# A change to a kernel

A Trainium2 kernel in raw Bass. Each change is traced through the code before it is run; then its result is given, and at the end why.

## The inputs

From the reference program:

~~~python
D_MODEL = 1024
BATCH = 1
SEQ = 2048
DEPTH = 1
DEC_BATCH = 8
DEC_SEQ = 8
PAST_LEN = 4096
PAGE_SIZE = 128
HEAD_DIM = 64
N_HEADS = D_MODEL // HEAD_DIM
SWA_HEADS = N_HEADS // 2
GDN_HEADS = N_HEADS - SWA_HEADS
SWA_KV_HEADS = 2
GQA_GROUP = SWA_HEADS // SWA_KV_HEADS
WINDOW = 128
ATTN_SCALE = HEAD_DIM ** -0.5
GDN_DK = HEAD_DIM
GDN_DV = HEAD_DIM
CONV_W = 4
GDN_CHUNK = 64
N_GROUPS = 8
EXPERTS_PER_GROUP = 8
N_EXPERTS = N_GROUPS * EXPERTS_PER_GROUP
TOP_K_IN_GROUP = 2
D_EXPERT = D_MODEL // 4
MOE_BLOCK = 128
EPS = 1e-6
SWA_Q = SWA_HEADS * HEAD_DIM
SWA_KV = SWA_KV_HEADS * HEAD_DIM
GDN_QK = GDN_HEADS * GDN_DK
GDN_V = GDN_HEADS * GDN_DV
GDN_CONV_CH = 2 * GDN_QK + GDN_V
D_MIX = SWA_Q + GDN_V
IN_SPLITS = (SWA_Q,
             SWA_Q + SWA_KV,
             SWA_Q + 2 * SWA_KV,
             SWA_Q + 2 * SWA_KV + GDN_CONV_CH,
             SWA_Q + 2 * SWA_KV + GDN_CONV_CH + GDN_V,
             SWA_Q + 2 * SWA_KV + GDN_CONV_CH + GDN_V + GDN_HEADS)
~~~

The reference program's inputs, by name, type and shape:

~~~text
x_prompt: float32 [1, 2048, 1024]
x_sample: float32 [8, 8, 1024]
cache_swa_k: float32 [1, 8, 128, 2, 64]
cache_swa_v: float32 [1, 8, 128, 2, 64]
state_gdn_conv: float32 [1, 8, 3, 1536]
state_gdn: float32 [1, 8, 8, 64, 64]
norm_mix: float32 [1, 1024]
w_in: float32 [1, 1024, 2832]
swa_sinks: float32 [1, 8]
gdn_conv_w: float32 [1, 4, 1536]
gdn_A_log: float32 [1, 8]
gdn_dt_bias: float32 [1, 8]
gdn_norm_w: float32 [1, 64]
w_out: float32 [1, 1024, 1024]
norm_ffn: float32 [1, 1024]
w_router_group: float32 [1, 1024, 8]
b_router_group: float32 [1, 8]
w_router_expert: float32 [1, 1024, 64]
b_router_expert: float32 [1, 8, 8]
w_exp_gate: float32 [1, 64, 1024, 256]
w_exp_up: float32 [1, 64, 1024, 256]
w_exp_down: float32 [1, 64, 256, 1024]
norm_final: float32 [1024]
~~~

## The kernel

This version passes the check below. Parts that the changes do not touch are left out, as marked.

~~~python
import math
from contextlib import ExitStack
import numpy as np
import concourse.bass as bass
from concourse import mybir
F32 = mybir.dt.float32
I32 = mybir.dt.int32
U32 = mybir.dt.uint32
ALU = mybir.AluOpType
ACT = mybir.ActivationFunctionType
AX = mybir.AxisListType.X
P = 128
D = 1024
SEQ = 2048
NT = SEQ // P
DB, DT = 8, 8
NS = DB * DT
NTOK = SEQ + NS
TILES = NT + 1
# ... lines 20 to 22 left out
W = 128
CW = 4
CC = 3 * H * HD
QKV = H * HD + 2 * KVH * HD
ZAB = H * HD + 2 * H
DIN = QKV + CC + ZAB
KC = D // P
NG, EPG = 8, 8
NE = NG * EPG
NR = NG + NE
DE = D // 4
EPS = 1e-6
ATT = HD ** -0.5
LEVELS = [2, 4, 8, 16, 32, 64]
# ... lines 37 to 44 stand in the diff
    i = np.arange(P)
    c = {}
    c["ident"] = np.eye(P)
    c["upto"] = (i[:, None] <= i[None, :])
    c["after"] = (i[:, None] > i[None, :])
    c["strict"] = (i[:, None] < i[None, :])
    c["pair1"] = (i[:, None] // 2 == i[None, :] // 2) & (i[:, None] < i[None, :])
    same = (i[:, None] // DT == i[None, :] // DT)
    c["s_upto"] = c["upto"] & same
    c["s_after"] = c["after"] & same
    c["s_strict"] = c["strict"] & same
    c["ones"] = np.ones((P, P))
    c["s_same"] = same
    lv = np.zeros((P, len(LEVELS), P // 2))
    for n, s in enumerate(LEVELS):
        e = np.arange(P // 2)
        j = e // s * 2 * s + e % s
        lv[:, n] = (i[:, None] // s == j[None, :] // s + 1)
    c["levels"] = lv.reshape(P, -1)
    c["steps"] = np.stack([(i[:, None] % HD) // z == np.arange(HD)[None, :] // z for z in STEPS], 1).reshape(P, -1)
    c["levels64"] = np.tile(lv[0:P // 2, 0:-1, 0:P // 4], (2, 1, 1)).reshape(P, -1)
    k = np.arange(2 * W)
    qi = W + i
    band = (k[None, :] <= qi[:, None]) & (qi[:, None] - k[None, :] < W)
    c["band"] = np.where(band, 0.0, NEG)
    c["band0"] = np.where(band & (k[None, :] >= W), 0.0, NEG)
    ks = np.arange(W + DT)
    qs = W + i % DT
    c["s_band"] = np.where((ks[None, :] <= qs[:, None]) & (qs[:, None] - ks[None, :] < W), 0.0, NEG)
    c["s_own"] = (i[:, None] // DT == np.arange(DB)[None, :])
    c["qscale"] = np.tile(np.where(np.arange(2 * H) < H, HD ** -0.5, 1.0), (P, 1))
    c["first8"] = np.tile(NG - np.arange(NG), (P, 1))
    c["half"] = np.full((P, 2 * H), -0.5)
    c["tokid"] = (np.arange(TILES)[None, :] * P + i[:, None])
# ... lines 79 to 84 stand in the diff
    return {k: np.ascontiguousarray(v, dtype=np.float32) for k, v in c.items()}
CONST_SHAPES = {k: v.shape for k, v in constants().items()}
class Chain:
    def __init__(self, eng, sem):
        self.eng, self.sem, self.base, self.n = eng, sem, 0, 0
    def at(self, base):
        self.base, self.n = base, 0
    def __call__(self, ins):
        self.n += 1
        ins.then_inc(self.sem, 1)
        self.eng.wait_ge(self.sem, self.base + self.n)
class Phase(ExitStack):
# ... lines 97 to 99 left out
    def sb(self, name, shape, dt=F32):
        return self.enter_context(self.nc.sbuf_tensor(self.prefix + name, shape, dt))
    def psum(self, shape, name="ps"):
        return self.enter_context(self.nc.psum_tensor(self.prefix + name, shape, F32))
    def sem(self, name):
        self.sems.append(self.enter_context(self.nc.semaphore(self.prefix + name)))
        return self.sems[-1]
    def block(self):
        self.push(lambda kind, error, trace: self.clear() if kind is None else None)
        return self.enter_context(self.nc.Block())
    def clear(self):
        with self.nc.Block() as block:
            @block.sync
            def _(sp):
                for sem in self.sems:
                    sp.sem_clear(sem)
def apart(eng, held, value):
    eng.nop(nofuse=True)
    eng.wait_ge(held, value)
def rows(ap, i, n=P):
    return ap[bass.ds(i * P, n), :]
class Count:
    def __init__(self, sem, n=1):
        self.sem, self.n = sem, n
    def after(self, eng, t, k=None):
        if t >= 0:
            eng.wait_ge(self.sem, self.n * t + (self.n if k is None else k))
def project_in(nc, A, S):
    WK, WC, WZ, WV = H * HD, H * HD + KVH * HD, H * HD + KVH * HD + CC, 2 * H * HD + KVH * HD + CC
    WAB = WV + KVH * HD
    ST, SN = 4, SEQ // 4
    JOBS = [("conv", c) for c in (4, 5, 6, 7, 0, 1, 2, 3, 8, 9, 10, 11)] + [("window", m) for m in range(5)]
    JOBS += [(kind, j) for j in range(4) for kind in ("gate", "values")]
    NJ = len(JOBS)
# ... lines 134 to 138 left out
    ON_ACT = [k in ("conv", "values") for k, _ in JOBS]
# ... lines 140 to 142 left out
    with Phase(nc, "p1_") as ctx:
        sb, sem = ctx.sb, ctx.sem
        on = Once(ctx)
        two = range(2)
# ... lines 147 to 170 left out
        ab = sb("ab", [P, TILES, 2 * H])
        log_rate, shift = sb("log_rate", [P, H]), sb("shift", [P, H])
        TH = TILES * H
        room = spread[:].rearrange("p a n -> p (a n)")
        xg, eg, gb = (room[:, at:at + k * TH].rearrange("p (t h) -> p t h", t=TILES)
                      for at, k in ((0, 2), (2 * TH, 2), (4 * TH, 3)))
        zero = sb("zero", [P, P])
        ps = ctx.psum([P, 8, 512])
# ... lines 179 to 189 left out
        win_out, z_out, v_out = ([sem(f"{n}{b}_out") for b in two] for n in ("win", "z", "v"))
        kv_out = [sem(f"kv{b}_out") for b in range(3)]
# ... lines 192 to 197 left out
        MOVES = sum(max(lo, 512 * g) < min(hi, 512 * (g + 1)) for g in range(6) for lo, hi, _, _ in PIECES)
        block = ctx.block()
        def n_rows(t):
            return P if t < NT else NS
        def freed(eng, n):
            if n >= 0:
                before = sum(ON_ACT[i % NJ] for i in range(n + 1))
                if ON_ACT[n % NJ]:
                    eng.wait_ge(freed_act.sem, before)
                else:
                    eng.wait_ge(freed_vec.sem, n + 1 - before)
# ... lines 209 to 211 left out
        def _(sp):
            def load_x(t):
                turned.after(sp, t - 2)
                sp.dma_start(x[t % 2][0:n_rows(t)], rows(xp, t) if t < NT else xs).then_inc(x_in[t % 2], 16)
            load_x(0)
            load_x(1)
            sp.dma_start(gain[:], A["norm_mix"].to_broadcast([P, D])).then_inc(on["consts_in"], 16)
# ... lines 219 to 235 left out
            sp.dma_start(log_rate[:], A["gdn_A_log"].to_broadcast([P, H])).then_inc(on["gates_in"], 16)
            sp.dma_start(shift[:], A["gdn_dt_bias"].to_broadcast([P, H])).then_inc(on["gates_in"], 16)
# ... lines 238 to 241 left out
            sp.wait_ge(on["zeroed"], 1)
            for n in two:
                sp.dma_start(S["ak"][n][:, 0:W], zero[:]).then_inc(on["misc_out"], 16)
            sp.dma_start(S["av"][0:W, :], zero[:]).then_inc(on["misc_out"], 16)
            def store_samples():
                sp.wait_ge(on["us_ready"], 5)
                for g in range(6):
                    r = slice(g % 2 * NS, g % 2 * NS + NS)
                    for lo, hi, name, to in PIECES:
                        a, b = max(lo, 512 * g), min(hi, 512 * (g + 1))
                        if a < b:
                            src = us[r, g // 2, a - 512 * g:b - 512 * g]
                            c = slice(to + a - lo, to + b - lo)
                            dst = conv_s[:, CW - 1:, c] if name == "conv" else rows(S[name], NT, NS)[:, c]
# ... lines 256 to 278 left out
            def spread_roots(s, u):
                for a in two:
                    h = 2 * u + a
                    sp.dma_start(spread[a * HD:(a + 1) * HD],
                                 S["roots"][s, :, h:h + 1, :].rearrange("g o n -> o g n").to_broadcast([HD, 4, SN])
                                 ).then_inc(spread_in.sem, 16)
            for s in range(ST):
                cols = slice(s * SN, (s + 1) * SN)
                for n in range(NJ + 1):
                    if s == ST - 1 and n == BACK_AT:
                        store_samples()
                    if n in TURN_AT:
                        t = 4 * (s + 1) + TURN_AT[n] + 2
                        if t < TILES:
# ... lines 293 to 313 left out
                    if n < NJ and JOBS[n][0] == "gate":
                        t = 4 * s + JOBS[n][1]
                        freed(sp, NJ * s + n)
                        sp.dma_start(rows(S["z"], t), zst[t % 2][:]).then_inc(z_out[t % 2], 16)
# ... lines 318 to 321 left out
                    if n > BACK_AT:
                        k = n - BACK_AT - 1
                        at, tile = 8 * s + k, 4 * s + k % 4
                        col = slice(H * HD, 2 * H * HD) if k < 4 else slice(0, H * HD)
                        if k < 4:
                            back_act.after(sp, 4 * s + k)
                        else:
                            back_vec.after(sp, 4 * s + k - 4)
                        sp.dma_start(rows(S["kv"], tile)[:, col], kvst[at % 3]).then_inc(kv_out[at % 3], 16)
            sp.wait_ge(on["kp_ready"], 1)
            sp.dma_start(S["kp"], kp[:]).then_inc(on["misc_out"], 16)
            sp.dma_start(S["last3"], last3[:]).then_inc(on["misc_out"], 16)
            sp.wait_ge(on["gb_ready"], 3)
            sp.dma_start(S["gb"].rearrange("(n p) c -> p n c", p=P), gb).then_inc(on["gb_out"], 16)
# ... lines 336 to 342 stand in the diff
                                                if win_users(s, m) % 2 == b))
                sp.wait_ge(z_out[b], 16 * NT // 2)
                sp.wait_ge(v_out[b], 16 * NT // 2)
            for b in range(3):
                sp.wait_ge(kv_out[b], 16 * len(range(b, 8 * ST, 3)))
        @block.gpsimd
        def _(pool):
            nc.gpsimd.memset(tails[:], 0.0)
            nc.gpsimd.memset(ab[:], 0.0)
            nc.gpsimd.memset(zero[:], 0.0).then_inc(on["zeroed"], 1)
            pool.wait_ge(on["consts_in"], 80)
            def root(t):
                b, r = t % 2, n_rows(t)
# ... lines 356 to 362 left out
            for s in range(ST):
                for t in range(4 * s + 4, min(4 * s + 8, TILES)):
# ... lines 365 to 368 left out
                nc.gpsimd.tensor_tensor(roots[:], roots[:], half[:, 0:1].to_broadcast([P, SN // 8]), ALU.pow
# ... lines 370 to 374 left out
        def _(act):
            def square(t):
                r = n_rows(t)
# ... lines 378 to 386 left out
            def fill(s, i, c, job):
# ... lines 388 to 391 left out
                else:
                    act.wait_ge(on["zeroed"], 1)
# ... lines 394 to 407 left out
            def values(t, job):
                b = t % 2
                acc_done.after(act, job)
                act.wait_ge(v_out[b], 16 * (t // 2))
                nc.scalar.copy(vst[b][:], ps[:, job % 4, 0:KVH * HD])
                nc.scalar.copy(ab[:, t, :], ps[:, job % 4, KVH * HD:KVH * HD + 2 * H]).then_inc(freed_act.sem, 1)
            def back(s, k):
                at = 8 * s + k
                back_turned.after(act, at)
                act.wait_ge(kv_out[at % 3], 16 * (at // 3))
                if s == ST - 1:
# ... lines 419 to 430 stand in the diff
                evacuate_x(t)
                if t + 2 < 4:
                    square(t + 2)
            for s in range(ST):
                for n in range(NJ + 1):
                    job = NJ * s + n
                    kind, k = JOBS[n] if n < NJ else ("", 0)
                    before, kb = JOBS[n - 1] if n else ("", 0)
                    if n in SQUARE_AT and 4 * s + 4 + SQUARE_AT[n] < TILES:
                        square(4 * s + 4 + SQUARE_AT[n])
                    if n in TURN_AT and 4 * s + 4 + TURN_AT[n] < TILES:
# ... lines 442 to 444 left out
                    if before == "conv":
# ... lines 446 to 452 left out
                    if s == ST - 1 and n in SAMPLE_AT and SAMPLE_AT[n] < 2:
                        g = SAMPLE_AT[n]
                        act.wait_ge(on["sampled"], g + 1)
                        for b in range(3):
                            act.wait_ge(kv_out[b], 16 * len(range(b, 8 * s, 3)))
                        if g == 0:
                            nc.scalar.copy(us[0:NS, 0, :].rearrange("p (m a d) -> p a m d", m=4, a=2),
                                           ps[0:NS, 7, :].rearrange("p (a m d) -> p a m d", m=4, a=2)
                                           ).then_inc(on["us_ready"], 1)
                            nc.scalar.copy(us[NS:P, 0, :], ps[NS:P, 7, :]).then_inc(on["us_ready"], 1)
                        else:
# ... lines 464 to 470 stand in the diff
            nc.scalar.activation(log_rate[:], log_rate[:], ACT.Exp).then_inc(on["rate_ready"], 1)
            act.wait_ge(on["abs_ready"], 1)
            nc.scalar.activation(eg, eg, ACT.Exp, scale=-1.0).then_inc(on["exps_ready"], 1)
            act.wait_ge(on["exps_ready"], 1)
            nc.scalar.activation(eg, eg, ACT.Ln, bias=1.0).then_inc(on["log_ready"], 1)
            act.wait_ge(on["soft_ready"], 1)
            nc.scalar.activation(gb[:, :, H:2 * H], eg[:, :, H:], ACT.Exp, scale=-1.0).then_inc(on["gb_ready"], 1)
        @block.vector
        def _(dve):
            stt = nc.vector.scalar_tensor_tensor
            def norm(t):
                b, r = t % 2, n_rows(t)
# ... lines 483 to 505 left out
            def window(s, m, job):
                b = win_users(s, m) % 2
                acc_done.after(dve, job)
                before = [(r, k) for r in range(ST) for k in range(5) if win_users(r, k) < win_users(s, m)]
                dve.wait_ge(win_out[b], 16 * sum(3 if k == 4 else 1 for r, k in before if win_users(r, k) % 2 == b))
# ... lines 511 to 530 left out
            for s in range(ST):
                for n in range(NJ + 1):
                    job = NJ * s + n
                    kind, k = JOBS[n] if n < NJ else ("", 0)
                    before, kb = JOBS[n - 1] if n else ("", 0)
                    if n in NORM_AT and 4 * s + 4 + NORM_AT[n] < TILES:
                        norm(4 * s + 4 + NORM_AT[n])
                    if n in TURN_AT and 4 * s + 4 + TURN_AT[n] < TILES:
# ... lines 539 to 541 left out
                    if before == "conv":
# ... lines 543 to 567 left out
            nc.vector.tensor_tensor(xg[:, :, 0:H], ab[:, :, 0:H], bc(shift[:], [P, TILES, H], 1), ALU.add
# ... lines 569 to 576 left out
            stt(gb[:, :, 0:H], eg[:, :, 0:H], -1.0, bc(log_rate[:], [P, TILES, H], 1), ALU.mult, ALU.mult
# ... lines 578 to 580 left out
        def _(pe):
            mm, tr = nc.tensor.matmul, nc.tensor.transpose
            def turn(t):
                r = n_rows(t)
# ... lines 585 to 649 left out
            for s in range(ST):
                xt_vec.after(pe, 4 * s + 3)
                xt_act.after(pe, 4 * s + 3)
                for n in range(NJ + 1):
                    job = NJ * s + n
                    if n in TURN_AT and 4 * s + 4 + TURN_AT[n] < TILES:
# ... lines 656 to 678 left out
class Signal:
    def __init__(self, sem, n, ahead=1):
        self.sem, self.n, self.ahead = sem, n, ahead
    def back(self, i, d):
        return self.n * (i + (1 + self.ahead - d))
    def before(self, i):
# ... lines 685 to 687 left out
    def all(self, i):
        return self.back(i, 0)
def bc(ap, shape, axis):
    return ap.unsqueeze(axis).to_broadcast(shape)
def mix_prompt(nc, A, S, O):
    GH = H * HD
    NL = len(STEPS)
    with Phase(nc, "p3_") as ctx:
        sb, sem = ctx.sb, ctx.sem
        on = Once(ctx)
        two = range(2)
# ... lines 699 to 705 left out
        ident, upto, after, pair1, ones = (sb(n, [P, P]) for n in ("ident", "upto", "after", "pair1", "ones"))
# ... lines 707 to 741 left out
        ps = ctx.psum([P, 8, 512], "ps")
# ... lines 743 to 770 left out
        SMALL = [(after, A["c_after"]), (upto, A["c_upto"]), (ones, A["c_ones"]), (ident, A["c_ident"]),
# ... lines 772 to 774 left out
                 (sinks_in, A["swa_sinks"].to_broadcast([P, H])),
# ... lines 776 to 780 left out
        WEIGHTS += [(w_out[:, 4:8], w_delta.rearrange("(c p) n -> p c n", p=P)),
                    (gain, A["norm_ffn"].to_broadcast([P, D])),
# ... lines 783 to 793 left out
        def _(sp):
            def load(dst, src, sem):
                sp.dma_start(dst if isinstance(dst, bass.AP) else dst[:], src).then_inc(sem, 16)
# ... lines 797 to 802 left out
            def load_values(t):
# ... lines 804 to 806 left out
                load(kv[b][:].rearrange("p u h d -> p (u h d)"), rows(S["kv"], t), kv_in[b])
            def load_window(t):
# ... lines 809 to 815 left out
                load(zs[b][:].rearrange("p h d -> p (h d)"), rows(S["z"], t), z_in[b])
# ... lines 817 to 829 left out
            load(x, rows(A["x_prompt"][0], 0), x_in.sem)
            for t in range(2, NT):
# ... lines 832 to 834 left out
                load(x, rows(A["x_prompt"][0], t - 1), x_in.sem)
                load_window(t)
            h_ready.after(sp, NT - 2)
            load(x, rows(A["x_prompt"][0], NT - 1), x_in.sem)
# ... lines 839 to 884 left out
        def _(act):
# ... lines 886 to 967 left out
            def layer_square(t):
                h_ready.after(act, t)
                act.dma_start(rows(S["h"], t), h[:]).then_inc(h_out.sem, 16)
                hr_ready.after(act, t - 1)
                nc.scalar.activation(hsq[:], h[:], ACT.Square, accum_out=hss[:]).then_inc(hsq_ready.sem, 1)
            def turned_hn(t):
                hn_ready.after(act, t)
                act.dma_start(rows(S["hn"], t), hn[:].rearrange("p c q -> p (c q)")).then_inc(hn_out.sem, 16)
# ... lines 976 to 978 left out
            def logits(t):
# ... lines 980 to 983 left out
                act.dma_start(rows(S["logits"], t), lg[:]).then_inc(lg_out.sem, 16)
# ... lines 985 to 1265 left out
        def _(pe):
# ... lines 1267 to 1462 left out
            for n, m in enumerate((upto, after, ones)):
# ... lines 1464 to 1559 left out
def mix_samples(nc, A, S, O):
    GH = H * HD
    R = NS
    KV = KVH * HD
    BP = DB // 2
    with Phase(nc, "p4_") as ctx:
        sb, sem = ctx.sb, ctx.sem
        on = Once(ctx)
# ... lines 1568 to 1573 left out
        ident, upto, after, strict, pair1, ones = (sb(n, [P, P]) for n in
                                                   ("ident", "upto", "after", "strict", "pair1", "ones"))
# ... lines 1576 to 1609 left out
        ps = ctx.psum([P, 8, 512], "ps")
        CONSTS = [(taps[:, t, :], S["conv_s"].rearrange("(b t) n -> b t n", b=DB)[:, t:t + DT, :]) for t in range(CW)]
        CONSTS += [(qkv[:], rows(S["qkv"], NT, R)), (zab[:], rows(S["zab"], NT, R)), (gb[:], rows(S["gb"], NT, R)[:, 0:2 * H]),
# ... lines 1613 to 1615 left out
                   (v_new[:], rows(S["qkv"], NT, R)[:, GH + KV:].rearrange("(b t) c -> t b c", b=DB)),
                   (w_conv[:], A["gdn_conv_w"].to_broadcast([R, CW, CC])),
# ... lines 1618 to 1620 left out
                   (gain[:], A["norm_ffn"].to_broadcast([R, D])),
                   (gain_o[:], A["gdn_norm_w"].unsqueeze(1).to_broadcast([R, H, HD])),
                   (ident[:], A["c_ident"]), (upto[:], A["c_s_upto"]), (after[:], A["c_s_after"]),
                   (strict[:], A["c_s_strict"]), (pair1[:], A["c_pair1"]), (ones[:], A["c_ones"]),
# ... lines 1625 to 1631 left out
        s_rows = rows(S["qkv"], NT, R).rearrange("(b t) c -> b t c", b=DB)
        COPIES = []
        for name, cache, at in (("k", A["cache_swa_k"], GH), ("v", A["cache_swa_v"], GH + KV)):
            new = O[name + "_sample"][0].rearrange("b j h d -> b j (h d)")
            last = S["kp"] if name == "k" else S["av"][SEQ:SEQ + W, :]
            COPIES += [(O[name + "_prompt"][0, 0].rearrange("j h d -> j (h d)"), last),
# ... lines 1638 to 1644 left out
        def _(sp):
# ... lines 1646 to 1662 left out
            sp.dma_start(rows(S["h"], NT, R), h[:]).then_inc(on["stored"], 16)
            sp.wait_ge(on["hn_ready"], 1)
            sp.dma_start(rows(S["hn"], NT, R), hn.rearrange("p c q -> p (c q)")).then_inc(on["stored"], 16)
            sp.wait_ge(on["lg_ready"], 1)
            sp.dma_start(rows(S["logits"], NT, R), lg[:]).then_inc(on["stored"], 16)
# ... lines 1668 to 1752 left out
        def _(dve):
# ... lines 1754 to 1825 left out
            tt(tmp[:], bc(vn[:], [R, H, DB, HD], 2), own_seq[0:R].unsqueeze(1).unsqueeze(3).to_broadcast([R, H, DB, HD]),
# ... lines 1827 to 1850 left out
        def _(pe):
# ... lines 1852 to 1865 left out
            mm(ps[:, 3, 64:64 + DB * H], ones[0:R, :], g_own[:].rearrange("p b h -> p (b h)"), start=True, stop=True
# ... lines 1867 to 1957 left out
            t.then_inc(on["proj_done"], 1)
            pe.wait_ge(on["hn_ready"], 1)
            for c in range(KC):
                t = tr(ps[:, 5, c * R:(c + 1) * R], hn[:, c, :], ident[0:R, 0:R])
            t.then_inc(on["hnt_turned"], 1)
            pe.wait_ge(on["hnt_ready"], 1)
            for c in range(KC):
                t = mm(ps[0:R, 2, 0:NR], mixt[:, c, :], w_route[:, c, :], start=(c == 0), stop=(c == KC - 1))
            t.then_inc(on["lg_done"], 1)
def moe(nc, A, S, O):
    T, G, E = TILES, NG, EPG
# ... lines 1969 to 1975 stand in the diff
    with Phase(nc, "p5_") as ctx:
        sb, sem = ctx.sb, ctx.sem
        on = Once(ctx)
        signals = []
        def signal(name, n=1, ahead=2):
            signals.append(Signal(sem(name), n, ahead))
            return signals[-1]
        ring = range(R)
        two = range(2)
        w_arena = sb("w_arena", [P, R * (2 * KC * DE + FC * D)])
        x_arena = sb("x_arena", [P, R * D + 2 * D])
        y_arena = sb("y_arena", [P, 2 * D + 6 * DE])
        h_all = sb("h_all", [P, T, D])
        def cut(arena, at, shape):
            size = math.prod(shape)
            ap = arena[:, at:at + size]
            if len(shape) == 2:
                return ap.rearrange("p (a b) -> p a b", a=shape[0])
            if len(shape) == 3:
                return ap.rearrange("p (a b c) -> p a b c", a=shape[0], b=shape[1])
            return ap
        GU, DN = 2 * KC * DE, FC * D
        w_gu = [cut(w_arena, b * (GU + DN), (2, KC, DE)) for b in ring]
        w_dn = [cut(w_arena, b * (GU + DN) + GU, (FC, D)) for b in ring]
        x = [cut(x_arena, b * D, (D,)) for b in ring]
        xt = [cut(x_arena, (R + b) * D, (KC, P)) for b in two]
        y = [cut(y_arena, b * D, (D,)) for b in two]
        th = [cut(y_arena, 2 * D + b * DE, (DE,)) for b in two]
# ... lines 2004 to 2010 stand in the diff
        base = cut(x_arena, 4 * TE, (T + 1, NE))
        blk = cut(x_arena, 0, (NE, NB))
        oh = [oh0, oh1]
        in_lane = cut(x_arena, 0, (T, 2, P))
        in_block = cut(y_arena, 0, (T, 2, SLOTS))
        lg = cut(y_arena, 0, (T, NR))
        gp, ep, cand, biased, oh_g, oh_e0, oh_e1 = (cut(y_arena, T * NR + k * TG, (T, G)) for k in range(7))
        oh_e = [oh_e0, oh_e1]
        at = T * NR + 7 * TG
        m, gw, ws = (cut(y_arena, at + k * T, (T,)) for k in range(3))
        at += 3 * T
        nblk, cum0, cum1, own_of = (cut(y_arena, at + k * NE, (NE,)) for k in range(4))
        cum = [cum0, cum1]
        def four(t):
            return t.rearrange("p t (g e) -> p t g e", g=G)
        b_group, b_expert = sb("b_group", [P, G]), sb("b_expert", [P, G, E])
        first8, tokid, block128 = sb("first8", [P, G]), sb("tokid", [P, T]), sb("block128", [P, NB])
        before, ones, ident = sb("before", [P, P]), sb("ones", [P, P]), sb("ident", [P, P])
        w, dest = sb("w", [P, T, 2]), sb("dest", [P, T, 2])
        dest_i = sb("dest_i", [P, T, 2], I32)
# ... lines 2031 to 2038 stand in the diff
        ps = ctx.psum([P, 8, 512])
# ... lines 2040 to 2046 stand in the diff
            ("midt_turned", 1), ("midt_ready", 1), ("down_done", 2)))
        y_vec, y_act = signal("y_vec", 1, 2), signal("y_act", 1, 2)
        gathered = [sem(f"gathered{c}") for c in range(CB)]
        stored = [sem(f"stored{c}") for c in range(OB)]
        LOADS = [(lg[:, 0:NT, :], S["logits"][0:SEQ].rearrange("(n p) c -> p n c", p=P)),
                 (lg[0:NS, NT, :], S["logits"][SEQ:NTOK]),
# ... lines 2053 to 2059 stand in the diff
        def n_blocks(eng):
            eng.wait_ge(on["owner_in"], 32)
            return eng.value_load(owner[0:1, P:P + 1], min_val=1, max_val=MAXB)
        def n_rows(t):
            return P if t < NT else NS
        @block.sync
        def _(sp):
            for sig in signals:
                sp.sem_inc(sig.sem, sig.n * sig.ahead)
            sp.wait_ge(on["cleared"], 1)
            for dst, src in LOADS:
                sp.dma_start(dst, src).then_inc(on["loaded"], 16)
# ... lines 2072 to 2074 left out
            sp.dma_start(h_all[0:NS, NT, :], S["h"][SEQ:NTOK]).then_inc(on["h_in"], 16)
            sp.wait_ge(on["owner_ready"], 1)
            with nc.allow_non_contiguous_dma(reason="the owners of the blocks to one row"):
                sp.dma_start(owner[0:1, 0:P], owner_c[:]).then_inc(on["owner_in"], 16)
            sp.dma_start(owner[0:1, P:P + 1], total_c[0:1, :]).then_inc(on["owner_in"], 16)
            total = n_blocks(sp)
            def load_weights(j, b):
                e = sp.value_load(owner[0:1, bass.ds(j, 1)], min_val=0, max_val=NE - 1)
                sp.wait_ge(gu_done.sem, gu_done.back(j, R))
                for t, (src, arrived) in enumerate(((wg, gate_in), (wu, up_in))):
                    sp.dma_start(w_gu[b][:, t].rearrange("p c f -> p (c f)"),
                                 src[bass.ds(e, 1)].rearrange("o (p c) f -> p (o c f)", p=P)).then_inc(arrived[b], 16)
                sp.wait_ge(down_done.sem, down_done.back(j, R))
                sp.dma_start(w_dn[b].rearrange("p c f -> p (c f)"),
                             wd[bass.ds(e, 1)].rearrange("o (p c) f -> p (o c f)", p=P)).then_inc(down_in[b], 16)
            with sp.Fori(0, total, R) as i:
                for b in ring:
# ... lines 2092 to 2101 stand in the diff
        def _(pool):
            pool.wait_ge(on["slots_ready"], 1)
            def gather(j, b):
                pool.wait_ge(turned.sem, turned.back(j, R))
                apart(pool, on["owner_in"], 32)
                nc.gpsimd.tensor_copy(slot[b][:], slots[:, bass.ds(j, 1)]).then_inc(slot_ready.sem, 1)
                pool.wait_ge(slot_ready.sem, slot_ready.all(j))
                apart(pool, on["owner_in"], 32)
# ... lines 2110 to 2143 stand in the diff
                act.wait_ge(on["shifted"], k + 1)
                nc.scalar.activation(t, t, ACT.Exp).then_inc(on["exps"], 1)
            def evacuate_x(j, b):
                act.wait_ge(turned.sem, turned.all(j))
                nc.scalar.copy(xt[b][:, 4:8, :], ps[:, 1, :].rearrange("p (c t) -> p c t", c=4)).then_inc(xt_act.sem, 1)
            total = n_blocks(act)
            evacuate_x(0, 0)
            evacuate_x(1, 1)
            with act.Fori(0, total, 2) as i:
                for b in two:
                    act.wait_ge(gu_done.sem, gu_done.all(i + b))
                    act.wait_ge(mid_ready.sem, mid_ready.back(i + b, 2))
                    nc.scalar.activation(th[b], ps[:, 2 + b, 0:DE], ACT.Tanh, scale=0.5).then_inc(th_ready.sem, 1)
                for b in two:
                    act.wait_ge(midt_turned.sem, midt_turned.all(i + b))
                    nc.scalar.copy(midt[b], ps[:, 4, 0:FC * P].rearrange("p (c t) -> p c t", c=FC)
# ... lines 2160 to 2172 stand in the diff
                c = t % 2
                act.wait_ge(on["summed"], t + 1)
                if t >= 2:
                    act.wait_ge(on["rs_ready"], t - 1)
                if t:
                    act.wait_ge(on["squared"], t)
                r = n_rows(t)
                nc.scalar.activation(y[0][0:r], out[t % OB][0:r], ACT.Square, accum_out=ss[c][0:r]).then_inc(on["squared"], 1)
        @block.vector
        def _(dve):
            own = Chain(dve, on["vec_own"])
            tt, red = nc.vector.tensor_tensor, nc.vector.tensor_reduce
# ... lines 2185 to 2191 left out
            def first_max(out, src, shape):
                own(red(m, src, AX, ALU.max))
                own(tt(cand, src, bc(m, shape, 2), ALU.is_equal))
                own(tt(cand, cand, bc(first8[:], shape, 1), ALU.mult))
                own(red(m, cand, AX, ALU.max))
                own(tt(out, cand, bc(m, shape, 2), ALU.is_equal))
# ... lines 2198 to 2200 left out
            s3, s4 = [P, T, G], [P, T, G, E]
# ... lines 2202 to 2209 left out
            own(tt(four(big), b_expert[:].unsqueeze(1).to_broadcast(s4), bc(oh_g, s4, 3), ALU.mult))
# ... lines 2211 to 2225 left out
            own(tt(w[:], w[:], bc(ws, [P, T, 2], 2), ALU.mult))
            dve.wait_ge(on["counted"], 1)
            total = ps[:, 3:6, :].rearrange("p a b -> p (a b)")
            for n in range(T):
                own(tt(base[:, n + 1, :], base[:, n, :], total[:, n * NE:(n + 1) * NE], ALU.add))
            own(tt(blk, bc(base[:, T, :], [P, NE, NB], 2), bc(block128[:], [P, NE, NB], 1), ALU.is_gt))
# ... lines 2232 to 2239 left out
            own(nc.vector.tensor_scalar(own_of, upto, tokid[:, 0:1], None, ALU.is_le))
            own(red(owner_f[:], own_of, AX, ALU.add))
            own(nc.vector.tensor_scalar_min(owner_f[:], owner_f[:], float(NE - 1)))
            own(nc.vector.tensor_copy(owner_c[:], owner_f[:]))
            nc.vector.tensor_copy(total_c[:], upto[:, NE - 1:]).then_inc(on["owner_ready"], 1)
            own(tt(nblk, upto, nblk, ALU.subtract))
            own(nc.vector.scalar_tensor_tensor(base[:, 0:T, :], bc(nblk, [P, T, NE], 1), float(P), base[:, 0:T, :],
                                               ALU.mult, ALU.add))
            own(tt(both.rearrange("p t e -> p (t e)"), base[:, 0:T, :].rearrange("p t e -> p (t e)"),
                   ps[:, 0:3, :].rearrange("p a b -> p (a b)")[:, 0:T * NE], ALU.add))
            for k in range(2):
                own(tt(oh[k], oh[k], both, ALU.mult))
                own(red(dest[:, :, k], oh[k], AX, ALU.add))
            own(nc.vector.tensor_copy(dest_i[:], dest[:]))
            own(nc.vector.tensor_scalar(hi[:], dest[:], 1.0 / P, (1.0 - P) / (2 * P), ALU.mult, ALU.add))
            own(nc.vector.tensor_scalar_add(hi[:], hi[:], WHOLE))
            own(nc.vector.tensor_scalar_add(hi[:], hi[:], -WHOLE))
# ... lines 2257 to 2268 stand in the diff
                                      ).then_inc(xt_vec.sem, 1)
            blocks = n_blocks(dve)
            evacuate_x(0, 0)
            evacuate_x(1, 1)
            with dve.Fori(0, blocks, 2) as i:
                for b in two:
                    dve.wait_ge(th_ready.sem, th_ready.all(i + b))
                    dve.wait_ge(midt_turned.sem, midt_turned.back(i + b, 2))
                    nc.vector.scalar_tensor_tensor(mid[b], th[b], 1.0, ps[:, 2 + b, 0:DE], ALU.add, ALU.mult
                                                   ).then_inc(mid_own.sem, 1)
                    dve.wait_ge(mid_own.sem, mid_own.all(i + b))
                    nc.vector.scalar_tensor_tensor(mid[b], mid[b], 0.5, ps[:, 2 + b, DE:], ALU.mult, ALU.mult
                                                   ).then_inc(mid_ready.sem, 1)
# ... lines 2282 to 2294 stand in the diff
                                               ).then_inc(on["half_sum"], 1)
                dve.wait_ge(on["half_sum"], t + 1)
                nc.vector.scalar_tensor_tensor(out[o][0:r], ya[1][c][0:r], w[0:r, t, 1:2], out[o][0:r], ALU.mult, ALU.add
                                               ).then_inc(on["summed"], 1)
            def scale(t):
                c, o, r = t % 2, t % OB, n_rows(t)
                dve.wait_ge(on["rs_ready"], t + 1)
                nc.vector.scalar_tensor_tensor(out[o][0:r], out[o][0:r], rs[c][0:r], gain[0:r], ALU.mult, ALU.mult
                                               ).then_inc(on["out_ready"], 1)
            add(0)
            for t in range(1, T):
                add(t)
                scale(t - 1)
            scale(T - 1)
        @block.tensor
        def _(pe):
# ... lines 2311 to 2313 left out
            for a, lhs in enumerate((before, ones)):
# ... lines 2315 to 2317 left out
            for n in range(T):
                r = n_rows(n)
                pe.wait_ge(on["in_lane"], n + 1)
                for k in range(2):
                    t = mm(ps[:, 7, 0:SLOTS], in_lane[0:r, n, k, :], in_block[0:r, n, k, :],
                           start=(n == 0 and k == 0), stop=(n == NT and k == 1))
            t.then_inc(on["listed"], 1)
# ... lines 2325 to 2331 left out
            total = n_blocks(pe)
# ... lines 2333 to 2335 left out
            with pe.Fori(0, total, R) as i:
                for half_ in range(0, R, 2):
                    for b in two:
                        j, bw = i + half_ + b, half_ + b
                        pe.wait_ge(xt_vec.sem, xt_vec.all(j))
                        pe.wait_ge(xt_act.sem, xt_act.all(j))
# ... lines 2342 to 2347 left out
                    for b in two:
                        j, bw = i + half_ + b, half_ + b
                        pe.wait_ge(mid_ready.sem, mid_ready.all(j))
# ... lines 2351 to 2356 left out
                        pe.wait_ge(midt_ready.sem, midt_ready.all(j))
                        pe.wait_ge(down_in[bw], 4 * i + 16)
                        for n in range(2):
                            pe.wait_ge(y_act.sem if n else y_vec.sem, y_vec.back(j, 1))
# ... lines 2361 to 2364 left out
def scratch(nc):
    def dram(name, shape, dt=F32):
        return nc.dram_tensor("s_" + name, shape, dt).ap()
    return {
        "qkv": dram("qkv", (TILES * P, QKV)),
        "zab": dram("zab", (TILES * P, ZAB)),
        "kq": dram("kq", (P, H // 2, 2, SEQ)),
        "kv": dram("kv", (SEQ, 2 * H * HD)),
        "aq": dram("aq", (P, 4, SEQ)),
        "ak": dram("ak", (2, P, W + SEQ)),
        "av": dram("av", (W + SEQ, KVH * HD)),
        "z": dram("z", (SEQ, H * HD)),
        "kp": dram("kp", (P, KVH * HD)),
        "last3": dram("last3", ((CW - 1) * CC // P, P)),
        "sums": dram("sums", (4, 4, 4, SEQ // 4)),
        "roots": dram("roots", (4, 4, 4, SEQ // 4)),
        "conv_s": dram("conv_s", (DB * (DT + CW - 1), CC)),
        "gb": dram("gb", (TILES * P, 3 * H)),
        "swa_s": dram("swa_s", (NS, H * HD)),
# ... lines 2384 to 2390 stand in the diff
    project_in(nc, A, S)
    mix_prompt(nc, A, S, O)
    mix_samples(nc, A, S, O)
    moe(nc, A, S, O)
_INS = ["x_prompt", "x_sample", "cache_swa_k", "cache_swa_v", "state_gdn_conv", "state_gdn", "norm_mix", "w_in",
        "swa_sinks", "gdn_conv_w", "gdn_A_log", "gdn_dt_bias", "gdn_norm_w", "w_out", "norm_ffn",
        "w_router_group", "b_router_group", "w_router_expert", "b_router_expert",
        "w_exp_gate", "w_exp_up", "w_exp_down", "norm_final"]
_OUTS = {"y_prompt": (1, SEQ, D), "y_sample": (DB, DT, D),
         "k_prompt": (1, 1, W, KVH, HD), "v_prompt": (1, 1, W, KVH, HD),
         "k_sample": (1, DB, W, KVH, HD), "v_sample": (1, DB, W, KVH, HD),
         "conv_prompt": (1, 1, CW - 1, CC), "conv_sample": (1, DB, CW - 1, CC),
         "gdn_prompt": (1, 1, H, HD, HD), "gdn_sample": (1, DB, H, HD, HD)}
def kernel(**inputs):
# ... lines 2405 to 2407 left out
    arrays, A, O = {}, {}, {}
    named = {n: np.ascontiguousarray(inputs[n]) for n in _INS}
    named["sink_rows"] = np.ascontiguousarray(
        np.broadcast_to(named["swa_sinks"].reshape(1, H, 1), (2, H, DT)).reshape(P, 1))
# ... lines 2412 to 2414 left out
        A[name] = nc.dram_tensor(f"in_{name}", a.shape, mybir.dt.from_np(a.dtype), kind="ExternalInput").ap()
# ... lines 2416 to 2420 left out
~~~

## The check

Each version is built for the chip and then run in the instruction-level simulator with its race detector on. The run must end, and the outputs must be finite and agree with the reference within bounds. A version can fail by a data race, a semaphore race, a deadlock, NaN or inf, wrong values, a read of memory that it has not written, or a refusal by the build. The simulator fills memory that was never written with NaN and refuses most reads of bytes that still belong to an earlier tile.

## Change 1, to the kernel above

~~~diff
--- before.py
+++ after.py
@@ -37,8 +37,6 @@
 SLEVELS = [2, 4]
 STEPS = [2, 4, 8, 16, 32]
 MAXB = (2 * NTOK + NE * (P - 1)) // P + 1
-MINB = 2 * NTOK // P
-YB = MAXB + 4
 WHOLE = float(3 << 22)
 NEG = -1e30
 def constants():
@@ -79,6 +77,8 @@
     j = np.arange(32)
     c["heads"] = np.stack([j[None, :] == 2 * u + i[:, None] // HD for u in range(2)], 1).reshape(P, -1)
     c["rscale"] = np.where(i % 32 < 16, HD ** -0.5, 1.0)[:, None]
+    c["rowid"] = (2 * P * np.arange(TILES)[None, :, None] + P * np.arange(2)[None, None, :] + i[:, None, None] + 1).reshape(P, -1)
+    c["spare"] = (2 * TILES * P + 1 + i)[:, None]
     c["lane"] = np.tile(i, (P, 1))
     c["blockid"] = np.tile(np.arange(MAXB + 1), (P, 1))
     c["block128"] = np.tile(np.arange(NTOK // P + 1) * P, (P, 1))
@@ -336,7 +336,6 @@
             sp.wait_ge(on["gb_out"], 16)
             sp.wait_ge(on["us_out"], 16 * MOVES)
             sp.wait_ge(on["misc_out"], 16 * 6)
-            sp.wait_ge(on["y_cleared"], 16 * NT)
             sp.wait_ge(kq_out, 16 * 8 * ST)
             for b in two:
                 sp.wait_ge(win_out[b], 16 * sum(3 if m == 4 else 1 for s in range(ST) for m in range(5)
@@ -419,12 +418,6 @@
                     act.wait_ge(on["us_out"], 16 * MOVES)
                     act.wait_ge(on["ab_in"], 16)
                 nc.scalar.mul(kvst[at % 3], ps[:, 7, :], 0.5).then_inc(back_act.sem, 1)
-            def clear(t):
-                if t == 0:
-                    act.wait_ge(on["zeroed"], 1)
-                lo, hi = (MINB + (YB - MINB) * n // NT for n in (t, t + 1))
-                act.dma_start(S["y"][lo * P:hi * P].rearrange("(p n) (k c) -> p (n k) c", p=P, c=P),
-                              zero[:].unsqueeze(1).to_broadcast([P, (hi - lo) * D // P, P])).then_inc(on["y_cleared"], 16)
             square(0)
             square(1)
             for t in range(4):
@@ -464,7 +457,6 @@
                             nc.scalar.copy(us[:, 1, :], ps[:, 7, :]).then_inc(on["us_ready"], 1)
                     if kind == "values":
                         values(4 * s + k, job)
-                        clear(4 * s + k)
                     if BACK_AT < n <= BACK_AT + 4:
                         back(s, n - BACK_AT - 1)
             act.wait_ge(on["gates_in"], 32)
@@ -1969,7 +1961,7 @@
     NB = NTOK // P + 1
     FC = DE // P
     R = 4
-    SLOTS = MAXB + 5
+    SLOTS = MAXB + 8
     wg, wu, wd = A["w_exp_gate"][0], A["w_exp_up"][0], A["w_exp_down"][0]
     yp = O["y_prompt"][0]
     ys = O["y_sample"].rearrange("b t d -> (b t) d")
@@ -2004,7 +1996,8 @@
         mid = [cut(y_arena, 2 * D + (2 + b) * DE, (DE,)) for b in two]
         midt = [cut(y_arena, 2 * D + (4 + b) * DE, (FC, P)) for b in two]
         CB, OB = 8, 8
-        ya = [[cut(w_arena, (2 * c + k) * D, (D,)) for c in range(CB)] for k in range(2)]
+        pair = [cut(w_arena, 2 * c * D, (2, D)) for c in range(CB)]
+        ya = [[pair[c][:, k, :] for c in range(CB)] for k in range(2)]
         out = [cut(w_arena, (2 * CB + c) * D, (D,)) for c in range(OB)]
         TG, TE = T * G, T * NE
         big, oh0, oh1, both, base = (cut(x_arena, k * TE, (T, NE)) for k in range(5))
@@ -2031,8 +2024,10 @@
         owner_f, owner_c, total_c = sb("owner_f", [P, 1]), sb("owner_c", [P, 1], I32), sb("total_c", [P, 1], I32)
         owner = sb("owner", [1, P + 1], I32)
         lane, hi, lo = sb("lane", [P, P]), sb("hi", [P, T, 2]), sb("lo", [P, T, 2])
-        slots = sb("slots", [P, SLOTS], I32)
+        slots, homes = sb("slots", [P, SLOTS], I32), sb("homes", [P, SLOTS], I32)
         slot = [sb(f"slot{b}", [P, 1], I32) for b in ring]
+        home = [sb(f"home{b}", [P, 1], I32) for b in two]
+        rowid, spare = sb("rowid", [P, T, 2]), sb("spare", [P, 1])
         gain = cut(y_arena, 2 * D, (D,))
         half = sb("half", [P, 2 * H])
         ss, ms, rs = ([sb(f"{n}{c}", [P, 1]) for c in two] for n in ("ss", "ms", "rs"))
@@ -2040,7 +2035,8 @@
         gate_in, up_in, down_in = ([sem(f"{n}{b}_in") for b in ring] for n in ("gate", "up", "down"))
         x_in = [sem(f"x{b}_in") for b in ring]
         slot_ready = signal("slot_ready", 1, 4)
-        y_out = [signal(f"y{b}_out", 16, 1) for b in two]
+        y_out = [sem(f"y{b}_out") for b in two]
+        home_ready = signal("home_ready", 1, 2)
         turned, xt_vec, xt_act = (signal(n, k, 4) for n, k in (("turned", 2), ("xt_vec", 1), ("xt_act", 1)))
         gu_done, th_ready, mid_own, mid_ready = (signal(n, 1, 4) for n in ("gu_done", "th_ready", "mid_own", "mid_ready"))
         midt_turned, midt_ready, down_done = (signal(n, k, 4) for n, k in (
@@ -2053,7 +2049,8 @@
                  (b_group[:], A["b_router_group"].to_broadcast([P, G])),
                  (b_expert[:], A["b_router_expert"].to_broadcast([P, G, E])),
                  (first8[:], A["c_first8"]), (tokid[:], A["c_tokid"]),
-                 (block128[:], A["c_block128"]), (before[:], A["c_strict"]), (ones[:], A["c_ones"]), (lane[:], A["c_lane"])]
+                 (block128[:], A["c_block128"]), (before[:], A["c_strict"]), (ones[:], A["c_ones"]), (lane[:], A["c_lane"]),
+                 (rowid[:].rearrange("p t k -> p (t k)"), A["c_rowid"]), (spare[:], A["c_spare"])]
         ALL_IN = 16 * len(LOADS)
         GROUPS = [(0, 512), (512, 512), (1024, T * NE - 1024)]
         block = ctx.block()
@@ -2092,10 +2089,20 @@
                     load_weights(i + b, b)
             sp.wait_ge(on["experts_stored"], 1)
             sp.dma_start(gain, A["norm_final"].unsqueeze(0).to_broadcast([P, D])).then_inc(on["tail_in"], 16)
+            def fetch(t):
+                r, c = n_rows(t), t % CB
+                if t >= CB:
+                    sp.wait_ge(on["summed"], t - CB + 1)
+                sp.dma_start(pair[c][0:r], S["y"][2 * P * t:2 * P * (t + 1)].rearrange("(k p) d -> p k d", k=2)[0:r]
+                             ).then_inc(gathered[c], 16)
+            for t in range(CB):
+                fetch(t)
             for t in range(T):
                 r = n_rows(t)
                 sp.wait_ge(on["out_ready"], t + 1)
                 sp.dma_start(rows(yp, t) if t < NT else ys, out[t % OB][0:r]).then_inc(stored[t % OB], 16)
+                if t + CB < T:
+                    fetch(t + CB)
             for c in range(OB):
                 sp.wait_ge(stored[c], 16 * len(range(c, T, OB)))
         @block.gpsimd
@@ -2110,34 +2117,37 @@
                 pool.indirect_dma_start(out=x[b], out_offset=None, in_=S["hn"],
                                         in_offset=bass.IndirectOffsetOnAxis(ap=slot[b][:, 0:1], axis=0)
                                         ).then_inc(x_in[b], 16)
+            def scatter(j, b, sent):
+                apart(pool, y_out[b], sent)
+                nc.gpsimd.tensor_copy(home[b][:], homes[:, bass.ds(j, 1)]).then_inc(home_ready.sem, 1)
+                pool.wait_ge(home_ready.sem, home_ready.all(j))
+                pool.wait_ge(y_vec.sem, y_vec.all(j))
+                pool.wait_ge(y_act.sem, y_act.all(j))
+                send(b)
+            def send(b):
+                pool.indirect_dma_start(out=S["y"], out_offset=bass.IndirectOffsetOnAxis(ap=home[b][:, 0:1], axis=0),
+                                        in_=y[b], in_offset=None).then_inc(y_out[b], 16)
             total = n_blocks(pool)
-            gather(0, 0)
-            gather(1, 1)
+            for b in two:
+                nc.gpsimd.tensor_copy(home[b][:], homes[:, SLOTS - 1:]).then_inc(on["spare_homes"], 1)
+            pool.wait_ge(on["spare_homes"], 2)
+            for b in two:
+                send(b)
+            for j in range(3):
+                gather(j, j)
             with pool.Fori(0, total, R) as i:
                 for b in ring:
-                    gather(i + b + 2, (b + 2) % R)
-            def fetch(t):
-                r, c = n_rows(t), t % CB
-                if t >= CB:
-                    pool.wait_ge(on["summed"], t - CB + 1)
-                for k in range(2):
-                    pool.indirect_dma_start(out=ya[k][c][0:r], out_offset=None, in_=S["y"],
-                                            in_offset=bass.IndirectOffsetOnAxis(ap=dest_i[0:r, t, k:k + 1], axis=0)
-                                            ).then_inc(gathered[c], 16)
+                    gather(i + b + 3, (b + 3) % R)
+                    scatter(i + b, b % 2, 8 * i + 16 * (b // 2) + 16)
             def root(t):
                 c, r = t % 2, n_rows(t)
                 pool.wait_ge(on["squared"], t + 1)
                 nc.gpsimd.tensor_scalar(ms[c][0:r], ss[c][0:r], 1.0 / D, EPS, ALU.mult, ALU.add).then_inc(on["ms_ready"], 1)
                 pool.wait_ge(on["ms_ready"], t + 1)
                 nc.gpsimd.tensor_tensor(rs[c][0:r], ms[c][0:r], half[0:r, 0:1], ALU.pow).then_inc(on["rs_ready"], 1)
-            pool.wait_ge(on["experts_stored"], 1)
             pool.wait_ge(on["tail_in"], 32)
-            for t in range(CB):
-                fetch(t)
             for t in range(T):
                 root(t)
-                if t + CB < T:
-                    fetch(t + CB)
         @block.scalar
         def _(act):
             for k, t in enumerate((gp, ep)):
@@ -2160,13 +2170,10 @@
                                    ).then_inc(midt_ready.sem, 1)
                     evacuate_x(i + b + 2, b)
                     act.wait_ge(down_done.sem, down_done.all(i + b))
-                    act.wait_ge(y_out[b].sem, 8 * i + 16)
+                    act.wait_ge(y_out[b], 8 * i + 16)
                     nc.scalar.copy(y[b][:, 512:], ps[:, 6, :]).then_inc(y_act.sem, 1)
-                    act.wait_ge(y_vec.sem, y_vec.all(i + b))
-                    act.wait_ge(y_act.sem, y_act.all(i + b))
-                    act.dma_start(rows(S["y"], i + b), y[b]).then_inc(y_out[b].sem, 16)
             for b in two:
-                act.wait_ge(y_out[b].sem, ((total + 3) >> 2) * 32 + 16)
+                act.wait_ge(y_out[b], ((total + 3) >> 2) * 32 + 16)
             apart(act, on["owner_in"], 32)
             act.sem_inc(on["experts_stored"], 1)
             for t in range(T):
@@ -2257,12 +2264,24 @@
             own(nc.vector.scalar_tensor_tensor(lo[:], hi[:], -float(P), dest[:], ALU.mult, ALU.add))
             tsk = [P, T, 2, SLOTS]
             own(tt(in_block, bc(bc(lane[:, 0:SLOTS], [P, 2, SLOTS], 1), tsk, 1), bc(hi[:], tsk, 3), ALU.is_equal))
-            own(tt(in_block, in_block, bc(bc(tokid[:], [P, T, 2], 2), tsk, 3), ALU.mult))
+            own(tt(in_block, in_block, bc(rowid[:], tsk, 3), ALU.mult))
             for t in range(T):
                 tt(in_lane[:, t], bc(lane[:], [P, 2, P], 1), bc(lo[:, t, :], [P, 2, P], 2), ALU.is_equal
                    ).then_inc(on["in_lane"], 1)
             dve.wait_ge(on["listed"], 1)
-            nc.vector.tensor_copy(slots[:], ps[:, 7, 0:SLOTS]).then_inc(on["slots_ready"], 1)
+            listed, tile, rem, none = (cut(x_arena, T * 2 * P + n * SLOTS, (SLOTS,)) for n in range(4))
+            own(nc.vector.tensor_copy(listed, ps[:, 7, 0:SLOTS]))
+            own(nc.vector.tensor_scalar(none, listed, 0.0, spare[:], ALU.is_equal, ALU.mult))
+            own(tt(none, none, listed, ALU.add))
+            own(nc.vector.tensor_scalar_add(homes[:], none, -1.0))
+            own(nc.vector.tensor_scalar(listed, listed, -1.0, 0.0, ALU.add, ALU.max))
+            own(nc.vector.tensor_scalar(tile, listed, 0.5 / P, (1.0 - 2 * P) / (4 * P), ALU.mult, ALU.add))
+            own(nc.vector.tensor_scalar_add(tile, tile, WHOLE))
+            own(nc.vector.tensor_scalar_add(tile, tile, -WHOLE))
+            own(nc.vector.scalar_tensor_tensor(rem, tile, -2.0 * P, listed, ALU.mult, ALU.add))
+            own(nc.vector.tensor_scalar(none, rem, float(P), -float(P), ALU.is_ge, ALU.mult))
+            own(tt(rem, rem, none, ALU.add))
+            nc.vector.scalar_tensor_tensor(slots[:], tile, float(P), rem, ALU.mult, ALU.add).then_inc(on["slots_ready"], 1)
             def evacuate_x(j, b):
                 dve.wait_ge(turned.sem, turned.part(j, 1))
                 nc.vector.tensor_copy(xt[b][:, 0:4, :], ps[:, 0, :].rearrange("p (c t) -> p c t", c=4)
@@ -2282,13 +2301,13 @@
                 for b in two:
                     evacuate_x(i + b + 2, b)
                     dve.wait_ge(down_done.sem, down_done.part(i + b, 1))
-                    dve.wait_ge(y_out[b].sem, 8 * i + 16)
+                    dve.wait_ge(y_out[b], 8 * i + 16)
                     nc.vector.tensor_copy(y[b][:, 0:512], ps[:, 5, :]).then_inc(y_vec.sem, 1)
             dve.wait_ge(on["tail_in"], 32)
             dve.wait_ge(on["h_in"], 32)
             def add(t):
                 c, o, r = t % CB, t % OB, n_rows(t)
-                dve.wait_ge(gathered[c], 32 * (t // CB + 1))
+                dve.wait_ge(gathered[c], 16 * (t // CB + 1))
                 if t >= OB:
                     dve.wait_ge(stored[o], 16 * (t // OB))
                 nc.vector.scalar_tensor_tensor(out[o][0:r], ya[0][c][0:r], w[0:r, t, 0:1], h_all[0:r, t, :], ALU.mult, ALU.add
@@ -2384,7 +2403,7 @@
         "h": dram("h", (NTOK, D)),
         "hn": dram("hn", (NTOK, D)),
         "logits": dram("logits", (TILES * P, NR)),
-        "y": dram("y", (YB * P, D)),
+        "y": dram("y", (2 * TILES * P + P, D)),
     }
 def build(nc, A, O):
     S = scratch(nc)
~~~

### Trace

1. Hunks in order.
 - Constants: `MINB`, `YB` removed; `c["rowid"]` (P×34) and `c["spare"]` (P×1) added.
 - `project_in`: `clear`, its call and the `y_cleared` wait removed.
 - `moe` sizes: `SLOTS` 102 → 105; `ya` becomes views of `pair[c]` in `w_arena`.
 - New tiles `homes`, `home[2]`, `rowid`, `spare`.
 - `y_out` becomes plain semaphores; `home_ready` is a signal with ahead 2. `LOADS` gains two entries.
 - sync: `fetch` by plain DMA, `gathered` +16 per tile.
 - gpsimd: `scatter`/`send` to `S["y"]`, two opening sends, gathers three ahead; its `fetch` removed.
 - scalar: y store removed. vector: `in_block` uses `rowid`; `listed`, `tile`, `rem`, `none` decode; waits adjusted.
 - `scratch`: `y` has 2·17·128+128 = 4480 rows.

2. Removal of the clear. Do waits remain on `y_cleared`? The increment and the sync wait go together. Is any fetched row unwritten? Every token and k gets a row 256t+128k+i. The last fetch takes `[0:r]`, 64 rows per k, exactly the sample tokens. Closed, given complete scatters.

3. Sizes. MAXB = (4224+8128)//128+1 = 97, SLOTS = 105. `in_block` needs 17·2·105 = 3570 of y_arena's 2048+1536 = 3584 elements. `in_lane` ends at 4352; the four rows of 105 end at 4772 of x_arena's 6144. `lane[:, 0:SLOTS]` is within 128. `pair` ends at 16D and `out` at 24D, and `w_arena` is 4·(4096+2048) = 24576 = 24D. All fit.

4. Overlap at 4352..4772. `base` lived there; its last read, producing `both`, is an earlier `own(...)`. `xt[0]` spans 4096..5120; its writers wait on `turned`, which needs a gathered x, and gathers begin after `pool.wait_ge(on["slots_ready"], 1)`. That increment sits on the instruction reading `tile` and `rem`. Closed.

5. Decode arithmetic. An entry is 256t+128k+i+1, at most 4352. After subtraction, L/256 − 255/512 has fraction from −0.498 to +0.498 around t, so adding and subtracting `WHOLE` gives t. `rem` loses 128 when at least 128, and `slots` = 128t+i, maximum 2111 < 2112. For an empty slot `listed` is 0: `none` = 4353+i, `homes` = 4352+i, at most 4479 < 4480; `slots` = 0. Fp32 is exact at these sizes, and only one matmul term per live slot is nonzero. `spare` and `rowid` arrive with `LOADS`. Each `own` waits before the next instruction. Values are right.

6. Slot indices. For i = 96, the gather index is at most 96+3+3 = 102 and the home index at most 99; the opening sends use column 104. All are below 105, and column 104 is beyond any live block, hence wholly spare rows.

7. Counts on `y_out`. Opening send: 16. Block j uses b = j%2 for the (j//2)th time; the producers wait 8i+16, so 16 at j=0,1, 32 at j=2,3. Pool's `sent` is 8i+16·(b//2)+16: 16, 16, 32, 32, then 48 at i=4. These agree, with one DMA in flight per semaphore. `home_ready.all(0)` = 3 = 2 pre-increments + 1. `y_vec.all(j)` is likewise j+3.

8. Trip counts. Pool steps by 4 while ACT and DVE step by 2: would total ≡ 1 or 2 mod 4 leave scatter without data? The passing kernel already ended ACT with `((total + 3) >> 2) * 32 + 16`, met by 16·ceil(total/2)+16 only for total ≡ 3 or 0. Routing is unchanged, so the total it completed with still holds. The count closes.

9. Deadlock. Could Pool starve PE? Order is `gather(j+3)` then `scatter(j)`. The ACT order puts `evacuate_x(i + b + 2, b)` before down of j, so block j needs gather j+2, already issued. `gather(j+3)` needs turned(j−1), earlier still. DVE at j+2 waits for scatter j, which needs only y of j. No cycle in the printed lines.

10. SBUF side of the opening sends. `y[b]` holds finite `in_block` data written before `slots_ready`; DVE and ACT overwrite it only after 16 on `y_out[b]`. `home[b]` is rewritten only after `apart(pool, y_out[b], sent)`. Closed.

11. DRAM side of the scatters. Which rows does each write? The opening pair is `for b in two: send(b)`, both with `homes[:, SLOTS - 1:]`. Each writes rows 4352..4479 of `S["y"]`, one from `y[0]` and one from `y[1]`. Between them there is no wait: the first increments `y_out[0]`, the second `y_out[1]`, and Pool waits on neither before the second issue. The Trainium skill (DMA: Bandwidth & Descriptors) states that two DMAs on one queue or engine are not ordered and that the completion semaphore is the ordering available. Within one DMA rows are distinct through `+ i`; across these two they coincide fully. This is an unordered write-write pair.

12. It continues in the loop. Scatter 0 waits y_out[0] ≥ 16, so it follows the first opening send, but its printed waits do not name `y_out[1]`. Neighbouring partly filled blocks j and j+1 also share spare rows at equal lanes with different semaphores. Do the values matter? Spare rows are never fetched, so the result stays right; the overlap in DRAM is still real.

13. The third gather ahead. With n trips, gathers reach index 4n+2, while evacuation reaches 4n+1. Before, `x_in[2]` ended at 16n; now it gets 16(n+1). Unchanged PE waits can ask at most 16n, since more would have hung before, and no added line waits for the rest. After the block `Phase.clear` runs `sp.sem_clear(sem)` over all semaphores, `x_in[2]` included. The last increment is not ordered with that clear. A second fault, met at the end.

14. Tail. ACT waits both `y_out` totals before `experts_stored`, then sync fetches. `pair[c]` reuse waits `summed`; the add waits 16·(t//8+1), matching one DMA per tile. Fetch 8 follows `out_ready` of tile 0 and needs `summed` ≥ 1. Closed.

15. Weighing. Arithmetic, sizes and counts hold. The opening sends overlap fully on every run and come before the unwaited gather. Whether the detector counts two same-queue indirect writes as ordered is the remaining doubt. The forecast is a data race on the spare rows of `S["y"]`, with the unwaited gather against the semaphore clear ranked second.

Verdict before the run: it fails with a data race (chance of passing: 38 in 100).

### Result

The version failed with a data race.

~~~text
RaceCondition: Single-core race (core 0)
WRITE(s_y) without proper synchronization with prior op WRITE(s_y) that updates p5_y0_out to 16, but this WRITE only waited on p5_y0_out >= 0 since its last clear or decrement (16 increments before that are not counted). Both are SDMA packets (numbered per (queue, engine) ring, over the whole run, in the order their producers registered them): prior is packet #0 on SWDGE queue 0 (qPoolDynamic) engine 0; current is packet #1 on SWDGE queue 0 (qPoolDynamic) engine 0: same ring (engine 0), but no packet from #0 up to (not including) #1 carries DMB or WB, and a bit on the later packet itself order [cut]
Prior Instruction I-15762 :  PL DMACopy out=[dt.float32@s_y_set:[[1024, 4480], [1, 1024]]] in=[dt.float32@p5_y_arena_set:[[3584, 128], [1, 1024]], dt.int32@p5_home0_set:[[1, 128], [1, 1]], R[Pool_last_index_15760]] queue=qPoolDynamic mode=Copy oob_is_err=True cce_op=AluOpType.bypass single_packet=False ant_dge_precooked=False  update:S[p5_y0_out]+=16
Current Instruction I-15765 :  PL DMACopy out=[dt.float32@s_y_set:[[1024, 4480], [1, 1024]]] in=[dt.float32@p5_y_arena_set+1024:[[3584, 128], [1, 1024]], dt.int32@p5_home1_set:[[1, 128], [1, 1]], R[Pool_last_index_15763]] queue=qPoolDynamic mode=Copy oob_is_err=True cce_op=AluOpType.bypass single_packet=False ant_dge_precooked=False  update:S[p5_y1_out]+=16
~~~

## Trying a fix

Step 11 found this: I-15762 and I-15765 are its opening `send(0)` and `send(1)`, packets #0 and #1 on engine 0, both covering rows 4352..4479. The loop overlap of step 12 and the `x_in[2]` gather of step 13 lack completion waits too. The order sentence is cut.

~~~diff
--- before.py
+++ after.py
@@ -2118,8 +2118,9 @@
                                         in_offset=bass.IndirectOffsetOnAxis(ap=slot[b][:, 0:1], axis=0)
                                         ).then_inc(x_in[b], 16)
-            def scatter(j, b, sent):
+            def scatter(j, b, sent, other):
                 apart(pool, y_out[b], sent)
                 nc.gpsimd.tensor_copy(home[b][:], homes[:, bass.ds(j, 1)]).then_inc(home_ready.sem, 1)
                 pool.wait_ge(home_ready.sem, home_ready.all(j))
+                pool.wait_ge(y_out[1 - b], other)
                 pool.wait_ge(y_vec.sem, y_vec.all(j))
                 pool.wait_ge(y_act.sem, y_act.all(j))
@@ -2134,4 +2135,5 @@
             for b in two:
                 send(b)
+                pool.wait_ge(y_out[b], 16)
             for j in range(3):
                 gather(j, j)
@@ -2139,5 +2141,5 @@
                 for b in ring:
                     gather(i + b + 3, (b + 3) % R)
-                    scatter(i + b, b % 2, 8 * i + 16 * (b // 2) + 16)
+                    scatter(i + b, b % 2, 8 * i + 16 * (b // 2) + 16, 8 * i + 16 * ((b + 1) // 2) + 16)
             def root(t):
                 c, r = t % 2, n_rows(t)
@@ -2146,4 +2148,5 @@
                 pool.wait_ge(on["ms_ready"], t + 1)
                 nc.gpsimd.tensor_tensor(rs[c][0:r], ms[c][0:r], half[0:r, 0:1], ALU.pow).then_inc(on["rs_ready"], 1)
+            pool.wait_ge(x_in[2], ((total + 3) >> 2) * 16 + 16)
             pool.wait_ge(on["tail_in"], 32)
             for t in range(T):
~~~

Every scatter now follows completion of the one before. The other buffer's counts are 8i+16, 8i+32, 8i+32 and 8i+48, reached by earlier sends alone, so no cycle arises. With n trips `x_in[2]` ends at 16(n+1), which Pool now awaits before the clear. Remaining risks are the register-valued waits in the build, and a fault in left-out lines that the first message hid. Both look smaller than the evidence for the counts. Chance of passing: 82 in 100.

The patched version passed the check.

The patch cures the fault: it orders every scatter after the one before. It was run in the simulator and not on a chip. It gives up having two scatters in flight, also where live rows are disjoint. Spare rows distinct per block and per opening send would be another cure. The first try's claim that the `x_in[2]` gather lacks a completion wait rests on left-out PE lines. The need of that added wait is unproven.

## Why change 1 failed

The rule is in the message and in the Trainium skill's page on DMA: the same queue or engine does not order two writes, but the full completion count of the earlier one does.

Before the change, `act.dma_start(rows(S["y"], i + b), y[b])` gave each block its own rows, so two stores in flight could not meet.

By the code a chip's outputs would not be harmed by this overlap: only spare rows coincide, `fetch` reads no row above 4287, and live rows are distinct. The ordering is truly absent, but only the checker objects. Not run on a chip.

The trace in hindsight. The forecast was right. Step 11 decided it, and step 12 rightly extended it to the loop, where the patched version adds its other wait.

Step 13 is not borne out: "The last increment is not ordered with that clear". Its count of 16(n+1) for `x_in[2]` holds, but no run reported a fault there, and the claim rested on left-out PE lines and on unseen block-end behaviour. The patched version adds a wait for that count, so its pass does not show that the wait was needed.

Step 8 leaned on an inferred `total`; the pass agrees with its conclusion. The pass also supports the decode, the sizes and the absence of a deadlock in the simulator. The doubt in step 15 about same-queue writes is settled by the message.

To carry over. When a change scatters through DMAs that can be in flight together, list the rows that each one writes, dummy and spare rows included. Where two can share a row, the later one must be ordered after the earlier one's completion, for instance by a wait for its full count, directly or through another engine. The same queue does not give that order, and the check asks for it even if nobody reads the row.
